# A change to a kernel

A Trainium2 kernel in raw Bass. Each change is traced through the code before it is run; then its result is given, and at the end why.

## The inputs

From the reference program:

~~~python
D_MODEL = 1024
BATCH = 1
SEQ = 256
DEPTH = 1
CHUNK = 64
PLE_DIM = 256
BRANCH_WIDTH = D_MODEL // 2
N_BRANCH = 4
SG_BLOCK = 128
SG_GROUPS = 4
SG_WIDTH = BRANCH_WIDTH
GLA_HEADS = 4
GLA_DK = 64
GLA_DV = BRANCH_WIDTH // GLA_HEADS
GLA_RANK = 16
GLA_TAU = 16.0
ATT_HEADS = 8
ATT_HD = BRANCH_WIDTH // ATT_HEADS
ATT_BAND = 9
MAX_REL = 256
REL_TABLE = CHUNK + MAX_REL
CONV_WIDTH = BRANCH_WIDTH
CONV_K = 31
D_FF = 4 * D_MODEL
EPS = 1e-6
NEG_INF = -1e30
IN_SPLITS = (SG_WIDTH, SG_WIDTH,
             GLA_HEADS * GLA_DK, GLA_HEADS * GLA_DK, GLA_HEADS * GLA_DV, GLA_HEADS * GLA_DV, GLA_RANK,
             ATT_HEADS * ATT_HD, ATT_HEADS * ATT_HD, ATT_HEADS * ATT_HD,
             CONV_WIDTH, CONV_WIDTH)
IN_COLS = 2 * SG_WIDTH + 2 * GLA_HEADS * GLA_DK + 2 * GLA_HEADS * GLA_DV + GLA_RANK + 3 * ATT_HEADS * ATT_HD + 2 * CONV_WIDTH
M_HEADS = 4
M_HEAD_DIM = 128
M_WIDTH = M_HEADS * M_HEAD_DIM
M_CONV = 4
M_CHUNK = 64
A_HEADS = 8
A_HEAD_DIM = 64
N_MOD = 6
def setup_inputs(seed=0):
    out = dict(first_inputs(seed))
    for name, value in second_inputs(seed + 1).items():
        if name != "x":
            out[name + "_2"] = value
    return out
def setup_inputs(seed=0):
    import zlib
    import numpy as np
    out = dict(_drawn_inputs(seed))
    spreads = {}
    factors = {'sg_ln_g': 4.262,
     'sg_ln_b': 8.0,
     'gla_b_a': 4.42,
     'gla_norm_g': 3.788,
     'conv_dw_b': 4.11,
     'conv_ln_g': 3.356,
     'conv_ln_b': 8.0,
     'b_gate': 8.0,
     'norm3_g': 8.0,
     'b_ple_gate': 8.0,
     'ada_b_2': 2.75,
     'norm1_g_2': 8.0,
     'norm2_g_2': 8.0,
     'normf_g_2': 26.611,
     'conv_b_2': 175.21,
     'm_norm_g_2': 31.552}
    for name, (base, spread) in spreads.items():
        noise = np.random.default_rng([zlib.crc32(name.encode()), seed]).standard_normal(out[name].shape)
        drawn = base * np.exp(spread * noise) if base else spread * noise
        out[name] = jnp.asarray(drawn.astype(out[name].dtype))
    for name, factor in factors.items():
        out[name] = (out[name] * factor).astype(out[name].dtype)
    return out
~~~

## The kernel

This version passes the check below. Parts that the changes do not touch are left out, as marked.

~~~python
from contextlib import ExitStack
import numpy as np
import concourse.bass as bass
from concourse import mybir
F32 = mybir.dt.float32
F32R = mybir.dt.float32r
I32 = mybir.dt.int32
ALU = mybir.AluOpType
ACT = mybir.ActivationFunctionType
AXX = mybir.AxisListType.X
D = 1024
T = 256
# ... lines 13 to 95 left out
    off, at = {}, 0
# ... lines 97 to 144 left out
LATE = 214
BETWEEN = {40: 3, 68: 7, 183: 5}
STEPS = {
    "r1": ([3], [4], [3, 5]),
    "xa": ([], [5, 6, 7, 9, 10], [5, 6, 7, 9]),
    "ga": ([12], [13], []),
# ... lines 151 to 159 stand in the diff
    "ada": ([], ADA, [58]),
    "sums": ([SUMS], [SUMS + 1, SUMS + 2], []),
    "r2": ([98], [96, 100, 101], [98]),
    "xb": ([], [173, 174, 175, 176, 177, 177], [174, 175, 176, 177]),
    "emb": ([], [165, 167, 169], [165, 167, 169]),
    "aw": ([173], [], []),
# ... lines 166 to 177 left out
    "mconv": ([], [*range(179, 188), 188, 188, 189], [182, 185, 188, 190]),
    "r4": ([232.5, 235], [], []),
    "x4": ([], [233, 234, 234, 234, 234, 234], [233, 234, 234, 235]),
    "zfin": ([], [235, 236, 237, 238], [236, 237]),
    "between": (list(BETWEEN), [], []),
}
# ... lines 184 to 190 stand in the diff
    def up(self, *name, by=1):
        self.n += by
        for each in (name if isinstance(name[0], tuple) else (name,)):
            self.value[each] = self.n
        return self.h, by
    def at(self, *name):
        return self.h, self.value[name] if self.fixed else 0
# ... lines 198 to 202 left out
    def wait_ge(self, h, value):
        if self.seen.get(h.name, 0) < value:
            self.seen[h.name] = value
            self.engine.wait_ge(h, value)
# ... lines 207 to 211 left out
def build(nc, A, out):
# ... lines 213 to 218 left out
    for name, after in STEPS.items():
# ... lines 220 to 228 left out
    with ctx:
# ... lines 230 to 253 left out
        nrm = sb("nrm", [128, 5 * T])
        acc, aw, std = nrm[:, 0:T], nrm[:, T:2 * T], nrm[:, 2 * T:3 * T]
        rbc, rbc2 = nrm[:, 3 * T:4 * T], nrm[:, 4 * T:5 * T]
        hv = [t512[i][:, j * T:(j + 1) * T] for i in range(2) for j in range(2)]
        banks = [ctx.enter_context(nc.psum_tensor(f"bank{i}", [128, 512], F32)) for i in range(8)]
        p1 = ExitStack()
        s1 = lambda name, shape, dt=F32: sb(name, shape, dt, p1)
# ... lines 261 to 263 left out
        TB = s1("TB", [128, 8, 384])
        bc1 = s1("bc1", [128, 1792])
        sgw = s1("sgw", [128, 4, 128])
        wa2 = s1("wa2", [16, 256])
# ... lines 268 to 270 left out
        gates = s1("gates", [128, 8, T])
        merged = s1("merged", [128, 8, T])
        u_t = merged[:, 0:4, :]
        vt = merged[:, 4:8, :].rearrange("p (a b) t -> p a (b t)", a=2)
        Yhi = [s1(f"Yhi{i}", [128, 4, T], F32R) for i in range(3)]
        Ylo = [s1(f"Ylo{i}", [128, 4, T], F32R) for i in range(3)]
        St = s1("St", [128, 4, 2, 128])
        Zhi, Zlo = (Yhi[1], Yhi[2]), (Ylo[1], Ylo[2])
        gk = s1("gk", [128, 2, 256])
        gv = s1("gv", [128, 2, 512])
        gq = s1("gq", [128, 2, T])
        gr = s1("gr", [128, 4, T])
        aT = nrm[:, 0:T]
        la = s1("la", [128, 2, 256])
        lb = s1("lb", [128, 2, 256])
        aq = s1("aq", [128, 4, T])
        ak = s1("ak", [128, 4, T])
        av = s1("av", [128, 2, 512])
        ypad = s1("ypad", [128, 4, 30 + T])
        cv = s1("cv", [128, 4, T])
        cg = s1("cg", [128, 4, T])
        dec = s1("dec", [128, 2, 4])
# ... lines 293 to 299 stand in the diff
        s2 = lambda name, shape, dt=F32: sb(name, shape, dt, p2)
        Fhi = s2("Fhi", [128, 32, T], F32R)
        Flo = s2("Flo", [128, 32, T], F32R)
        Bhi = s2("Bhi", [128, 2, T], F32R)
        arows = s2("arows", [128, 4, 768])
        s2("gap8", [128, 16])
# ... lines 306 to 316 left out
        aw2 = nrm[:, 0:2 * T]
# ... lines 318 to 373 left out
        def col(name, i=0, p=slice(0, 128)):
            return cols[p, COFF[name] + i:COFF[name] + i + 1]
        def mat(name, n=128):
            return mats[:, MATS[name]:MATS[name] + n]
        ident = mat("I")
        pairv = lambda b: b[:, :].rearrange("p (j t) -> p j t", j=2)
# ... lines 380 to 386 stand in the diff
        ar_in = signals("ar0 ar1 ar2 ar3")
        g1_in, cols_in, mats_in, bc1_in, sgw_in, wa2_in, tb_in, c_in, pos_in, pT_in, bc2_in, bg_in, stored = signals(
            "g1 cols_l mats_l bc1_l sgw_l wa2_l tb_l c_l pos_l pT_l bc2_l bg_l stored")
        hi, lo_v, mm, drained_s, drained_v = signals("hi lo_v mm drained_s drained_v")
        sq, added, summed, root, rstd = signals("sq added summed root rstd")
# ... lines 392 to 401 left out
        sg_v, sg_s, sg_pe = signals("sg_v sg_s sg_pe")
        gla_v, gla_s, gla_pe = signals("gla_v gla_s gla_pe")
        att_v, att_s, att_pe = signals("att_v att_s att_pe")
# ... lines 405 to 431 left out
        def drained(name, p):
            return (drained_s if drained_s.has(name, p) else drained_v).at(name, p)
        def sync_program(sp):
            w = Waiting(sp)
            def load_slab(s):
                if s >= NRAW:
                    w.wait_ge(*hi.at(s - NRAW))
                    w.wait_ge(*low(s - NRAW))
                sp.dma_start(raw[:, s % NRAW, :], A["stream"][s]).then_inc(*raw_in[s % NRAW].up(s, by=16))
            def fetch(n):
                if n < NADA:
                    if n >= 4:
                        w.wait_ge(*ada_v.at(n - 4))
                    else:
                        w.wait_ge(*gla_s.at("hi", 3))
                        w.wait_ge(*gla_v.at("lo", 3))
# ... lines 448 to 458 left out
            def rope():
                for n, p in enumerate(ROPE):
                    w.wait_ge(*drained("aqk", p))
# ... lines 462 to 469 left out
            for q, c in enumerate(XTILES):
                sp.dma_start(H[:, c, :], A["xT"][:, c, :]).then_inc(*x_in[q].up("in", by=16))
                load_slab(q)
            load_slab(3)
            sp.dma_start(cols[:, 8:NCOL], A["cols"][:, 8:NCOL]).then_inc(*cols_in.up("in", by=16))
            load_slab(4)
            load_slab(5)
            sp.dma_start(mats[:, :], A["mats"]).then_inc(*mats_in.up("in", by=16))
            load_slab(6)
            for name in NAMES:
                if name == "gt1":
                    w.wait_ge(*gla_pe.at("o", 1))
                    w.wait_ge(*gla_v.at("lo", 3))
# ... lines 483 to 487 left out
                if name == "gq":
                    sp.dma_start(TB[:, :, :], A["TB"]).then_inc(*tb_in.up("in", by=16))
                if name == "ff1":
                    w.wait_ge(*mm.at("wo", 3))
                    sp.dma_start(posi, A["pos"]).then_inc(*pos_in.up("in", by=16))
                    sp.dma_start(pT, A["pT"]).then_inc(*pT_in.up("in", by=16))
                if name == "mq0":
# ... lines 495 to 497 left out
                    sp.dma_start(bgates[:, :], A["cols"][0:8, at:at + 1].rearrange("c o -> o c").broadcast_to([128, 8]),
                                 allow_slow_non_contiguous=True
                                 ).then_inc(*bg_in.up("in", by=16))
                    sp.dma_start(bc2[:, :], A["bc2"]).then_inc(*bc2_in.up("in", by=16))
                for what, n in EVENTS[name]:
# ... lines 503 to 510 left out
                    if n == 7:
                        sp.dma_start(bc1[:, :], A["bc1"]).then_inc(*bc1_in.up("in", by=16))
                        sp.dma_start(sgw[:, :, :], A["sgw"]).then_inc(*sgw_in.up("in", by=16))
                        sp.dma_start(wa2[:, :], A["wa2"]).then_inc(*wa2_in.up("in", by=16))
            for h in range(2):
                for q in range(2):
                    at = slice(4 * q, 4 * q + 4)
                    w.wait_ge(*out_v.at(h, q))
                    sp.dma_start(out[:, at, TOK[h]], H[:, at, TOK[h]]).then_inc(*stored.up(h, q, by=16))
            w.wait_ge(*stored.at(1, 1))
        def tensor_program(pe):
# ... lines 522 to 532 left out
            def r1():
                w.wait_ge(*ones_v.at("set"))
                w.wait_ge(*added.at("r1", 4))
                for tt in range(2):
                    i = pe.matmul(banks[5][:, tt:tt + 1], t512[0][:, tt * 128:tt * 128 + 128], ones[:, 0:1],
                                  start=True, stop=True)
                i.then_inc(*summed.up("r1c"))
                pe.matmul(banks[3][:, 0:T], ones[:, :], t512[0][:, 0:T], start=True, stop=True
# ... lines 541 to 547 stand in the diff
                              ).then_inc(*conv_pe.up(tag))
                    yield
            def ga():
                w.wait_ge(*mats_in.at("in"))
                for tt in range(2):
                    w.wait_ge(*ga_s.at("rows", tt))
                    i = pe.transpose(banks[6][0:16, tt * 128:tt * 128 + 128], gat[:, tt, :], ident)
                i.then_inc(*gla_pe.up("ga"))
                yield
            def sg():
                for gp in range(2):
                    b = banks[(4, 7)[gp]]
                    w.wait_ge(*sgm_g.at("set"))
                    w.wait_ge(*sg_v.at("done", 1))
                    w.wait_ge(*drained("gv", 1))
# ... lines 563 to 569 left out
            def gla():
# ... lines 571 to 578 left out
                w.wait_ge(*gla_v.at("la"))
# ... lines 580 to 588 left out
                w.wait_ge(*drained("gv", 1))
                w.wait_ge(*gla_v.at("kd"))
                w.wait_ge(*gla_s.at("dec"))
                for c in range(4):
                    tt, ps = c // 2, slice(64 * (c % 2), 64 * (c % 2) + 64)
                    b = banks[(5, 6, 7, 4)[c]]
                    if c == 2:
                        w.wait_ge(*sg_v.at("add", 1, 1))
# ... lines 597 to 601 left out
                w.wait_ge(*drained("gq", 0))
                w.wait_ge(*gla_v.at("state", 3))
                for pr in range(2):
                    for c in range(4):
                        at = slice(pr * 256 + c * 64, pr * 256 + c * 64 + 64)
                        for hf in range(2):
                            hs = slice(64 * hf, 64 * hf + 64)
                            i = pe.matmul(banks[(6, 5)[hf]][:, at], St[hs, c, pr, :],
                                          gq[hs, pr, c * 64:(c + 1) * 64], start=True, stop=True)
                            if (pr, c) == (1, 3):
                                i.then_inc(*gla_pe.up("o", hf))
                yield
                for hf in range(2):
                    if hf:
                        w.wait_ge(*gla_s.at("root", 0))
                    w.wait_ge(*gla_s.at("sq", hf))
                    pe.matmul(banks[7][:, :], ones[:, :], scr[:, 0:512], start=True, stop=True
# ... lines 619 to 659 stand in the diff
                w.wait_ge(*ada_v.at(NADA - 1))
                w.wait_ge(*att_s.at("p", 3, 1))
                for j in range(6):
                    i = pe.transpose(banks[6 + j // 4][:, j % 4 * 128:j % 4 * 128 + 128],
                                     aacc[:, j * 128:j * 128 + 128], ident)
                i.then_inc(*ada_pe.up("turned"))
# ... lines 666 to 673 left out
            def normed():
                w.wait_ge(*added.at("A", 4))
                w.wait_ge(*drained("mq1", 1))
# ... lines 677 to 679 left out
            def ifg_task():
                w.wait_ge(*drained("mq1", 0))
# ... lines 682 to 688 left out
                for tt in range(2):
                    i = pe.transpose(b[:, 128 + tt * 128:256 + tt * 128], rc2[:, tt, :], ident)
                i.then_inc(*ifg_pe.up("rows"))
                yield
            def mlstm():
                for hp in range(2):
                    for i in range(2):
                        b = banks[3 + i]
                        w.wait_ge(*drained("mva", 1))
                        w.wait_ge(*drained("mvb", 1))
# ... lines 699 to 720 left out
                    for i in range(2):
# ... lines 722 to 724 left out
                        pe.matmul(b[:, 0:256], mv[:, 0, vs], Wt[:, i, 0:256], start=True, stop=False,
                                  skip_group_check=True)
                        pe.matmul(b[:, 128:256], mv[:, 1, vs], Wt[:, i, 256:384], start=False, stop=True,
                                  skip_group_check=True).then_inc(*ml_pe.up("h", hp, i))
# ... lines 729 to 736 left out
            def att2():
                for hp in range(4):
                    w.wait_ge(*rope_v.at("done", hp // 2))
                    w.wait_ge(*rope_v.at("done", 2 + hp // 2))
                    for hf in range(2):
                        hs = slice(64 * hf, 64 * hf + 64)
# ... lines 743 to 745 left out
                        pe.matmul(b[:, 0:128], a8[hs, hp, 0:128], a8[hs, 4 + hp, 0:128], start=True, stop=True)
                        pe.matmul(b[:, 128:384], a8[hs, hp, 128:256], a8[hs, 4 + hp, 0:256], start=True, stop=True
                                  ).then_inc(*att2_pe.up("s", hp, hf))
                    yield
                    for hf in range(2):
                        b, sp = banks[5 + hf], pbuf2[hf][0]
                        w.wait_ge(*att2_v.at("w", hp, hf))
                        for j in range(3):
                            i = pe.transpose(b[:, j * 128:(j + 1) * 128], sp[:, j * 128:(j + 1) * 128], ident)
                        i.then_inc(*att2_pe.up("t", hp, hf))
                    yield
                    w.wait_ge(*drained("av2", 1))
# ... lines 758 to 761 left out
                    for hf in range(2):
                        h, pt = 2 * hp + hf, pbuf2[hf][1]
                        o = banks[7][64 * hf:64 * hf + 64, 0:T]
                        w.wait_ge(*att2_s.at("p", hp, hf))
                        pe.matmul(o, av2[:, 0, h * 64:(h + 1) * 64], pt[:, 0:256], start=True, stop=False,
                                  skip_group_check=True)
                        pe.matmul(o[:, 128:256], av2[:, 1, h * 64:(h + 1) * 64], pt[:, 256:384], start=False,
                                  stop=True, skip_group_check=True).then_inc(*att2_pe.up("o", hp, hf))
# ... lines 770 to 777 left out
            tasks = {"between": between(), "ga": ga(), "r1": r1(), "r4": r4(), "conv": conv(), "sg": sg(), "gla": gla(), "att": att(), "sums": sums(), "r2": r2(),
                     "A": normed(), "aw": weighted(), "ifg": ifg_task(), "mlstm": mlstm(), "att2": att2()}
            def ready(name, k):
                if name in UNNORMED:
                    w.wait_ge(*xh_s.at(k))
                    w.wait_ge(*xh_v.at(k))
                    return Yhi[1 + k // 4][:, k % 4, :], Ylo[1 + k // 4][:, k % 4, :]
                if name == "br0":
                    w.wait_ge(*sg_s.at("hi", k // 2))
                    w.wait_ge(*sg_v.at("lo", k // 2))
                    return Yhi[0][:, k, :], Ylo[0][:, k, :]
                if name == "br1":
                    w.wait_ge(*gla_s.at("hi", k))
                    w.wait_ge(*gla_v.at("lo", k))
                    return Yhi[2][:, k, :], Ylo[2][:, k, :]
                if name == "br3":
                    w.wait_ge(*conv_s.at("hi", k))
# ... lines 795 to 802 stand in the diff
                    w.wait_ge(*merge_s.at(*of))
                    w.wait_ge(*merge_v.at("lo", *of))
                    return Zhi[k // 4][:, k % 4, :], Zlo[k // 4][:, k % 4, :]
                if name in ("ff1", "pg"):
                    of = {"ff1": "wo", "pg": "ff2"}[name]
                    w.wait_ge(*ga_s.at(of, k))
# ... lines 809 to 814 left out
                if name == "ple":
                    w.wait_ge(*emb_s.at("hi"))
                    w.wait_ge(*emb_v.at("lo"))
# ... lines 818 to 824 left out
                if name == "pa":
                    w.wait_ge(*att2_s.at("hi", k))
                    w.wait_ge(*att2_v.at("lo", k))
                    return Yahi[:, k, :], Yalo[:, k, :]
                if name == "pm":
                    w.wait_ge(*ml_s.at("hi", k))
                    w.wait_ge(*ml_v.at("lo", k))
                    return Ymhi[:, k, :], Ymlo[:, k, :]
                if name == "wo2":
                    w.wait_ge(*merge2_s.at(k // 2))
                    w.wait_ge(*merge2_v.at("lo", k // 2))
# ... lines 836 to 857 left out
            def bank(name, p):
                if (name, p) in ASIDE:
                    return banks[ASIDE[name, p]]
                if len(held) >= 3:
                    w.wait_ge(*drained(*held[-3]))
                held.append((name, p))
                return banks[(len(held) - 1) % 3]
            def weights(n=1):
                nonlocal u
                s, o = u // SLAB, u % SLAB
                if o == 0:
                    w.wait_ge(*hi.at(s))
# ... lines 870 to 877 left out
            def first_product(name):
# ... lines 879 to 882 left out
                for k in range(K):
# ... lines 884 to 888 left out
                    w.wait_ge(*(hi.at(s) if s else hi.at("half", k)))
# ... lines 890 to 907 left out
            for name in NAMES[1:]:
# ... lines 909 to 913 left out
                if kind == "T":
                    bs = [bank(name, tt) for tt in range(2)]
                    for k in range(K):
                        xh, xl = ready(name, k)
                        wh, wl = weights(PLAN[name][4] // 128)
                        if name in BESIDE:
                            first, n = BESIDE[name]
                            w.wait_ge(*hi.at(first))
# ... lines 922 to 937 left out
                for p in range(-(-m // 2)):
# ... lines 939 to 949 left out
                    for k in range(K):
                        xh, xl = ready(name, k)
                        for j in range(nt):
                            wh, wl = weights()
                            last = k == K - 1 and j == nt - 1
                            pe.matmul(os[j], wh, xl, start=k == 0 and (wide or j == 0), stop=False,
                                      skip_group_check=not wide)
                            pe.matmul(os[j], wl, xh, start=False, stop=False, skip_group_check=not wide)
                            i = pe.matmul(os[j], wh, xh, start=False, stop=k == K - 1 if wide else last,
                                          skip_group_check=not wide)
# ... lines 960 to 981 left out
        def vector_program(v):
# ... lines 983 to 1007 left out
            def reciprocal(tag, dst):
                w.wait_ge(*root.at(tag))
                v.reciprocal(dst, std).then_inc(*rstd.up(tag))
# ... lines 1011 to 1070 left out
            def conv():
# ... lines 1072 to 1093 left out
                for ct in range(4):
                    w.wait_ge(*conv_v.at("tap", 30, ct))
                    v.tensor_tensor(cv[:, ct, :], cv[:, ct, :], mu, ALU.subtract).then_inc(*conv_v.up("cent", ct))
# ... lines 1097 to 1103 left out
                v.reciprocal(rs, cg[:, 2, :]).then_inc(*conv_v.up("rs"))
# ... lines 1105 to 1108 left out
                for ct in range(4):
                    w.wait_ge(*conv_s.at("hi", ct))
                    v.tensor_tensor(Ylo[0][:, ct, :], ypad[:, ct, 0:T], Yhi[0][:, ct, :].bitcast(F32), ALU.subtract
                                    ).then_inc(*conv_v.up("lo", ct))
                    yield
            def sg():
                x, minus = [vt[:, tt, :] for tt in range(2)], stat[:, 12:14]
                w.wait_ge(*drained_s.at("v", 1))
                v.tensor_scalar(minus, stat[:, 0:2], -1.0 / 512, None, ALU.mult).then_inc(*sg_v.up("mean"))
                yield
                w.wait_ge(*sg_s.at("sd"))
                v.reciprocal(stat[:, 6:8], stat[:, 4:6]).then_inc(*sg_v.up("r"))
                w.wait_ge(*bc1_in.at("in"))
                for tt in range(2):
                    w.wait_ge(*sg_v.at("mean"))
                    v.scalar_tensor_tensor(out=x[tt], in0=x[tt], scalar=minus[:, tt:tt + 1], in1=bc1[:, 256:768],
                                           op0=ALU.add, op1=ALU.mult).then_inc(*sg_v.up("scaled", tt))
                    w.wait_ge(*sg_v.at("r"))
                    w.wait_ge(*sg_v.at("scaled", tt))
                    v.scalar_tensor_tensor(out=x[tt], in0=x[tt], scalar=stat[:, 6 + tt:7 + tt], in1=bc1[:, 768:1280],
                                           op0=ALU.mult, op1=ALU.add).then_inc(*sg_v.up("done", tt))
                    yield
                o = [scr[:, gp * 512:(gp + 1) * 512] for gp in range(2)]
                for gp in range(2):
                    w.wait_ge(*sg_pe.at(gp))
                    for n in range(2):
                        bv = banks[(4, 7)[gp]][:, :].rearrange("p (g n i) -> p g n i", g=2, n=2)[:, :, n, :]
                        ov = o[gp].rearrange("p (g n i) -> p g n i", g=2, n=2)[:, :, n, :]
                        bias = bc1[:, 1280 + gp * 256:1280 + gp * 256 + 256].rearrange("p (g i) -> p g i", g=2)
                        v.tensor_tensor(ov, bv, bias, ALU.add).then_inc(*sg_v.up("add", gp, n))
                    yield
                for gp in range(2):
                    w.wait_ge(*sg_v.at("add", gp, 1))
                    w.wait_ge(*drained("u", gp))
                    v.tensor_tensor(o[gp], o[gp], flat(u_t, gp), ALU.mult).then_inc(*sg_v.up("mul", gp))
                    yield
                for gp in range(2):
                    w.wait_ge(*sg_s.at("hi", gp))
                    v.tensor_tensor(flat(Ylo[0], gp), o[gp], flat(Yhi[0], gp).bitcast(F32), ALU.subtract
                                    ).then_inc(*sg_v.up("lo", gp))
# ... lines 1149 to 1153 left out
            def gla():
                w.wait_ge(*bc1_in.at("in"))
                w.wait_ge(*gla_pe.at("z"))
                for tt in range(2):
                    i = v.tensor_tensor(la[:, tt, :], banks[5][:, tt * 256:(tt + 1) * 256], bc1[:, 0:256], ALU.add)
                    i.then_inc(*gla_v.up("z", tt))
                yield
                w.wait_ge(*gla_s.at("abs"))
                w.wait_ge(*gla_v.at("z", 1))
                v.tensor_scalar(la[:, :, :], la[:, :, :], 0.0, None, ALU.min).then_inc(*gla_v.up("min"))
                yield
                w.wait_ge(*gla_v.at("min"))
                w.wait_ge(*gla_s.at("ln"))
                v.tensor_tensor(la[:, :, :], la[:, :, :], lb[:, :, :], ALU.subtract).then_inc(*gla_v.up("la"))
                yield
                w.wait_ge(*gla_s.at("x"))
                w.wait_ge(*drained("gk", 1))
                v.tensor_tensor(lb[:, :, :], lb[:, :, :], gk[:, :, :], ALU.mult).then_inc(*gla_v.up("kd"))
                yield
                for c in range(4):
                    b = banks[(5, 6, 7, 4)[c]]
                    w.wait_ge(*gla_pe.at("c", c))
                    if c:
                        w.wait_ge(*gla_s.at("dec"))
                        w.wait_ge(*gla_v.at("state", c - 1))
                    for pr in range(2):
                        for hf in range(2):
                            hs = slice(64 * hf, 64 * hf + 64)
# ... lines 1182 to 1187 left out
                    i.then_inc(*gla_v.up("state", c))
                    if c % 2:
                        yield
                for hf in range(2):
                    b, s, o = banks[(6, 5)[hf]], scr[:, 0:512], scr[:, 512:1024]
                    w.wait_ge(*gla_s.at("root", hf))
                    v.reciprocal(s, s).then_inc(*gla_v.up("r", hf))
                    w.wait_ge(*gla_v.at("r", hf))
                    v.tensor_tensor(o, b[:, :], s, ALU.mult).then_inc(*gla_v.up("o", hf))
                    w.wait_ge(*gla_v.at("o", hf))
                    w.wait_ge(*drained("gr", 1))
                    for pr in range(2):
                        h = 2 * pr + hf
                        v.scalar_tensor_tensor(out=gr[:, h, :], in0=o[:, pr * 256:(pr + 1) * 256],
                                               scalar=col("glag", h), in1=gr[:, h, :], op0=ALU.mult, op1=ALU.mult
                                               ).then_inc(*gla_v.up("w", h))
                    yield
                    for pr in range(2):
                        h = 2 * pr + hf
                        w.wait_ge(*gla_s.at("hi", h))
                        v.tensor_tensor(Ylo[2][:, h, :], gr[:, h, :], Yhi[2][:, h, :].bitcast(F32), ALU.subtract
                                        ).then_inc(*gla_v.up("lo", h))
                    yield
            def scores(hp, bank0, buf, st, bias, v_, s_, pe_, scale=None):
                for hf in range(2):
                    w.wait_ge(*pe_.at("s", hp, hf))
                    if hp:
                        w.wait_ge(*pe_.at("t", hp - 1, hf))
                    if scale is None:
                        i = v.tensor_tensor(buf[hf][0], banks[bank0 + hf][:, 0:384], bias(2 * hp + hf), ALU.add)
                    else:
                        i = v.scalar_tensor_tensor(out=buf[hf][0], in0=banks[bank0 + hf][:, 0:384], scalar=scale,
                                                   in1=bias(2 * hp + hf), op0=ALU.mult, op1=ALU.add)
                    i.then_inc(*v_.up("add", hp, hf))
                for hf in range(2):
                    w.wait_ge(*v_.at("add", hp, hf))
                    for j, x, y in TT:
                        v.tensor_reduce(st[:, 8 * hf + j:8 * hf + j + 1], buf[hf][0][:, x:y], AXX, ALU.max
                                        ).then_inc(*v_.up("max", hp, hf, j))
                for hf in range(2):
                    w.wait_ge(*v_.at("max", hp, hf, 1))
                    v.tensor_scalar(st[:, 8 * hf + 2:8 * hf + 4], st[:, 8 * hf:8 * hf + 2], -1.0, None, ALU.mult
                                    ).then_inc(*v_.up("n", hp, hf))
            def weigh(hp, buf, st, v_, s_):
                for hf in range(2):
                    w.wait_ge(*s_.at("x", hp, hf))
                    v.reciprocal(st[:, 8 * hf + 6:8 * hf + 8], st[:, 8 * hf + 4:8 * hf + 6]
                                 ).then_inc(*v_.up("r", hp, hf))
                for hf in range(2):
                    w.wait_ge(*v_.at("r", hp, hf))
                    for j, x, y in TT:
                        i = v.tensor_scalar(buf[hf][0][:, x:y], buf[hf][0][:, x:y],
                                            st[:, 8 * hf + 6 + j:8 * hf + 7 + j], None, ALU.mult)
# ... lines 1241 to 1254 stand in the diff
                    scores(hp, 5, pbuf2, stat3, lambda h: mat("CM", 384), att2_v, att2_s, att2_pe, 0.125)
                    yield
                    weigh(hp, pbuf2, stat3, att2_v, att2_s)
                    yield
                    w.wait_ge(*att2_s.at("hi", hp))
                    v.tensor_tensor(Yalo[:, hp, :], t512[1 - hp % 2][:, 0:T], Yahi[:, hp, :].bitcast(F32),
                                    ALU.subtract).then_inc(*att2_v.up("lo", hp))
# ... lines 1262 to 1304 left out
            def sums():
                w.wait_ge(*ada_pe.at("turned"))
# ... lines 1307 to 1391 left out
            def ifg_task():
# ... lines 1393 to 1398 left out
                v.tensor_tensor(lf[:, :, :], rcol[:, :, :], lf[:, :, :], ALU.subtract).then_inc(*ifg_v.up("lf"))
# ... lines 1400 to 1408 left out
                v.tensor_tensor(pick[:, :], ident[:, 0:4], ident[:, 32:36], ALU.add).then_inc(*ifg_v.up("pick"))
# ... lines 1410 to 1414 left out
            def mlstm():
# ... lines 1416 to 1423 left out
                for hp in range(2):
# ... lines 1425 to 1448 left out
                    for i in HF:
                        w.wait_ge(*ml_s.at("w", hp, i))
                        w.wait_ge(*ml_pe.at("qk", hp, i))
                        for j, x, y in TT:
                            k = v.scalar_tensor_tensor(out=Wp[:, i, x:y], in0=banks[3 + i][:, x:y], scalar=sc,
                                                       in1=Wt[:, i, x:y], op0=ALU.mult, op1=ALU.mult,
                                                       accum_out=mst[:, i, 8 + j:9 + j])
# ... lines 1456 to 1760 left out
                    v.tensor_tensor(Blo[:, :, :], pT, Bhi[:, :, :].bitcast(F32), ALU.subtract).then_inc(*emb_v.up("lo"))
# ... lines 1762 to 1785 left out
            def first_low(k):
                w.wait_ge(*x_in[(k > 0) + (k > 3)].at("in"))
                w.wait_ge(*xh_s.at(k))
                scaled_low(k % 4, col("n1g", k), Yhi[1 + k // 4], Ylo[1 + k // 4], k).then_inc(*xh_v.up(k))
            for q in range(2):
                first_low(q)
                c = slice(q * 512, q * 512 + 512)
                w.wait_ge(*hi.at("half", q))
# ... lines 1794 to 1822 left out
        def scalar_program(a):
            w = Waiting(a)
            highs = set()
            def high_part(s):
# ... lines 1827 to 1832 left out
                if name := beside(s):
                    x, y = narrow(name, s, raw[:, s % NRAW, :], joined[name][0])
                    a.activation(y, x, ACT.Copy).then_inc(*hi.up(s))
                    return
                a.activation(whi[:, s % NHL, :], raw[:, s % NRAW, :], ACT.Copy).then_inc(*hi.up(s))
            def square(tag, p, t):
                a.activation(t, H[:, 2 * p:2 * p + 2, :], ACT.Square).then_inc(*sq.up((tag, p)))
            def square_root(tag, b):
                w.wait_ge(*cols_in.at("in"))
                w.wait_ge(*summed.at(tag))
                a.activation(std, banks[b][:, 0:T], ACT.Sqrt, scale=1.0 / D, bias=col("eps")).then_inc(*root.up(tag))
            def split_x(m_, s_, hi_):
                for k in range(8):
                    w.wait_ge(*m_.at(k))
                    a.activation(hi_(k), hv[k % 4], ACT.Copy).then_inc(*s_.up(k))
                    if k % 2:
                        yield
            def split_shifted(shift, m_, s_):
                for k in range(8):
                    w.wait_ge(*m_.at(k))
                    a.activation(Ahi[:, k, :], hv[k % 4], ACT.Identity, bias=shift(k)).then_inc(*s_.up(k))
                    if k % 2:
                        yield
            def r1():
# ... lines 1857 to 1862 left out
                for p in range(2):
                    w.wait_ge(*rstd.at("r1c"))
                    w.wait_ge(*mm.at("v", p))
                    a.activation(vt[:, p, :], main["v", p][:, :], ACT.Gelu_apprx_tanh, scale=stat[:, 10 + p:11 + p],
                                 accum_out=stat[:, p:p + 1]).then_inc(*drained_s.up(("v", p)))
# ... lines 1868 to 1870 left out
            def conv():
                w.wait_ge(*conv_pe.at("mean"))
                a.activation(cg[:, 0, :], banks[3][:, 0:T], ACT.Copy, scale=1.0 / 512).then_inc(*conv_s.up("mu"))
# ... lines 1874 to 1881 left out
                for ct in range(4):
# ... lines 1883 to 1886 left out
                    a.activation(Yhi[0][:, ct, :], ypad[:, ct, 0:T], ACT.Copy).then_inc(*conv_s.up("hi", ct))
                    yield
            def sg():
                for tt in range(2):
                    w.wait_ge(*sg_v.at("mean"))
                    a.activation(scr[:, 512 * tt:512 * tt + 512], vt[:, tt, :], ACT.Square, bias=stat[:, 12 + tt:13 + tt],
                                 accum_out=stat[:, 2 + tt:3 + tt]).then_inc(*sg_s.up("sq", tt))
# ... lines 1894 to 1897 left out
                for gp in range(2):
                    w.wait_ge(*sg_v.at("mul", gp))
                    a.activation(flat(Yhi[0], gp), scr[:, gp * 512:(gp + 1) * 512], ACT.Copy
                                 ).then_inc(*sg_s.up("hi", gp))
                    yield
            def gla():
                w.wait_ge(*gla_v.at("z", 1))
# ... lines 1905 to 1907 left out
                a.activation(lb[:, :, :], lb[:, :, :], ACT.Exp, scale=-1.0).then_inc(*gla_s.up("exp"))
                yield
                w.wait_ge(*gla_s.at("exp"))
                a.activation(lb[:, :, :], lb[:, :, :], ACT.Ln, bias=1.0).then_inc(*gla_s.up("ln"))
                yield
                w.wait_ge(*gla_pe.at("U"))
                a.activation(lb[:, :, :], banks[5][:, :], ACT.Exp, scale=1.0 / 16).then_inc(*gla_s.up("x"))
                w.wait_ge(*gla_pe.at("IND"))
                a.activation(dec[:, :, :], banks[6][:, 0:8], ACT.Exp, scale=1.0 / 16).then_inc(*gla_s.up("dec"))
                yield
                for hf in range(2):
                    w.wait_ge(*gla_pe.at("o", hf))
                    w.wait_ge(*(gla_v.at("o", 0) if hf else sg_v.at("lo", 1)))
# ... lines 1921 to 1923 left out
                    a.activation(scr[:, 0:512], banks[7][:, :], ACT.Sqrt, scale=1.0 / 128, bias=col("eps")
                                 ).then_inc(*gla_s.up("root", hf))
                    yield
                    for pr in range(2):
                        h = 2 * pr + hf
                        w.wait_ge(*gla_v.at("w", h))
                        a.activation(Yhi[2][:, h, :], gr[:, h, :], ACT.Copy).then_inc(*gla_s.up("hi", h))
                    if hf:
                        yield
            def exps(hp, buf, st, v_, s_):
                for hf in range(2):
                    w.wait_ge(*v_.at("n", hp, hf))
                    for j, x, y in TT:
                        i = a.activation(buf[hf][0][:, x:y], buf[hf][0][:, x:y], ACT.Exp,
                                         bias=st[:, 8 * hf + 2 + j:8 * hf + 3 + j],
                                         accum_out=st[:, 8 * hf + 4 + j:8 * hf + 5 + j])
                    i.then_inc(*s_.up("x", hp, hf))
            def turned(hp, bank0, buf, s_, pe_):
                for hf in range(2):
                    w.wait_ge(*pe_.at("t", hp, hf))
                    if hp:
# ... lines 1945 to 1957 stand in the diff
                    exps(hp, pbuf2, stat3, att2_v, att2_s)
                    yield
                    turned(hp, 5, pbuf2, att2_s, att2_pe)
                    yield
                    t = t512[1 - hp % 2][:, 0:T]
                    if hp >= 2:
                        w.wait_ge(*att2_v.at("lo", hp - 2))
                    w.wait_ge(*att2_pe.at("o", hp, 1))
                    a.activation(t, banks[7][:, 0:T], ACT.Identity, bias=col("bav", hp)).then_inc(*att2_s.up("o", hp))
                    w.wait_ge(*att2_s.at("o", hp))
                    a.activation(Yahi[:, hp, :], t, ACT.Copy).then_inc(*att2_s.up("hi", hp))
                    yield
            def trig():
                for dst, shift, name in ((sinT, 0.0, "sin"), (cosT, float(np.float32(np.pi / 2)), "cos")):
                    w.wait_ge(*trig_v.at("angle", shift))
                    for q in range(4):
                        r = slice(32 * q, 32 * q + 32)
# ... lines 1975 to 2019 left out
            def ifg_task():
# ... lines 2021 to 2023 left out
                a.activation(lf[:, :, :], lf[:, :, :], ACT.Exp, scale=-1.0).then_inc(*ifg_s.up("exp"))
                yield
                w.wait_ge(*ifg_s.at("exp"))
                a.activation(lf[:, :, :], lf[:, :, :], ACT.Ln, bias=1.0).then_inc(*ifg_s.up("ln"))
                a.activation(onesr[:, :], ones[:, :], ACT.Copy).then_inc(*ifg_s.up("ones"))
                yield
                w.wait_ge(*ifg_pe.at("rows"))
                a.activation(rrow[:, :], banks[3][:, 128:384], ACT.Copy).then_inc(*ifg_s.up("rhi"))
                yield
            def mlstm():
                for hp in range(2):
# ... lines 2035 to 2039 left out
                    for i in range(2):
                        w.wait_ge(*ml_v.at("f", hp, i))
                        a.activation(mst[:, i, 6:8], mst[:, i, 4:6], ACT.Exp).then_inc(*ml_s.up("f", hp, i))
                    yield
                    for i in range(2):
                        w.wait_ge(*ml_pe.at("t", hp, i))
                        a.activation(Wt[:, i, :], banks[3 + i][:, 0:384], ACT.Copy).then_inc(*ml_s.up("p", hp, i))
# ... lines 2047 to 2050 left out
                    for i in range(2):
# ... lines 2052 to 2054 left out
                        a.activation(nhi[:, i, :], hsc[:, i, 0, :], ACT.Copy).then_inc(*ml_s.up("nhi", hp, i))
# ... lines 2056 to 2061 left out
                    for i in range(2):
                        h = 2 * hp + i
                        w.wait_ge(*ml_v.at("y", h))
                        a.activation(Ymhi[:, h, :], hsc[:, i, 1, :], ACT.Copy).then_inc(*ml_s.up("hi", h))
# ... lines 2066 to 2087 left out
            def zfin():
# ... lines 2089 to 2095 left out
                a.activation(flat(Uhi, 0), sg_[:, 0, :], ACT.Copy).then_inc(*xu_s.up(0))
# ... lines 2097 to 2100 left out
            def gain(tag, p, of):
                w.wait_ge(*(drained_v if tag == "wo" else res_v).at(tag, p))
                for k in (2 * p, 2 * p + 1):
                    a.activation(Ahi[:, k, :], H[:, k, :], ACT.Copy, scale=col(of, k)).then_inc(*ga_s.up((tag, k)))
            def ahead(tag, p, g, hi_):
# ... lines 2106 to 2108 left out
                for k in (2 * p, 2 * p + 1):
                    if (tag, p) == ("pg", 3):
                        w.wait_ge(*res_v.at(tag, p, k - 6))
                    a.activation(hi_[:, k, 0:T], H[:, k, :], ACT.Copy, scale=g(k)).then_inc(*ah_s.up((tag, k)))
            def shift(tag, src, hi_):
                for c in (T, T + 1):
                    a.activation(hi_[:, :, c], src, ACT.Copy).then_inc(*shift_s.up(tag, c))
# ... lines 2116 to 2452 left out
~~~

## The check

Each version is built for the chip and then run in the instruction-level simulator with its race detector on. The run must end, and the outputs must be finite and agree with the reference within bounds. A version can fail by a data race, a semaphore race, a deadlock, NaN or inf, wrong values, a read of memory that it has not written, or a refusal by the build. The simulator fills memory that was never written with NaN and refuses most reads of bytes that still belong to an earlier tile.

## Change 1, to the kernel above

~~~diff
--- before.py
+++ after.py
@@ -151,9 +151,9 @@
     "sg": ([15, 15], [9, 12, 13, 16, 17, 22, 24, 25, 26], [10, 23, 24]),
     "gla": ([19, 26, 28, 32, 34, 39], [20, 22, 24, 27, 29, 30, 36, 38, 41, 43],
             [20, 21, 22, 26, 33, 34, 37, 39, 42]),
-    "att": ([44, 49, 50.5, 50.5, 55, 56, 56, 61, 62.5, 62.5, 67, 68],
-            [n for h in range(4) for n in (45 + 6 * h, 47 + 6 * h, 51 + 6 * h)],
-            [n for h in range(4) for n in (45 + 6 * h, 49 + 6 * h, 50 + 6 * h)]),
+    "att": ([44, 50, 52.5, 52.5, 58, 60.5],
+            [45, 46, 48, 49, 54, 54, 55, 56, 57, 62],
+            [45, 46, 50, 52, 54, 55, 58, 60]),
     "conv": ([73, 78.5], [*(n for n in range(18, 70) if n not in (36, 41, 63, 64)), 72, 75, 76, 79, 80, 81, 82, 83],
              [73, 75, 78, 79, 80, 81, 82]),
     "trig": ([], [98, 100, 102, 104, 106, 108], [104, 110]),
@@ -184,7 +184,7 @@
 WARM = 11
 TOK = (slice(0, 128), slice(128, 256))
 XTILES = (slice(0, 1), slice(1, 4), slice(4, 8))
-TAPS = [3] * 13 + [4] * 2 + [5] * 3 + [3, 2] + [1] * 10 + [2] * 7 + [3] * 11
+TAPS = [3] * 13 + [4] * 2 + [5] * 3 + [3, 2] + [1] * 10 + [3, 4, 3, 3, 1, 1, 1, 1] + [3] * 10
 class Signal:
     def __init__(self, h):
         self.h, self.n, self.value, self.fixed = h, 0, {}, False
@@ -293,7 +293,7 @@
         stat = s1("stat", [128, 16])
         scr = s1("scr", [128, 1024])
         P1 = s1("P1", [128, 2, 384])
-        stat2 = s1("stat2", [128, 16])
+        stat2 = s1("stat2", [128, 2, 16])
         gat = s1("gat", [128, 2, 16])
         p1.close()
         p2 = ExitStack()
@@ -380,7 +380,7 @@
         flat = lambda t, p: t[:, 2 * p:2 * p + 2, :].rearrange("p a t -> p (a t)")
         half = lambda j: slice(j * T, (j + 1) * T)
         TT = ((0, 0, 128), (1, 128, 384))
-        pbuf = [(P1[:, 0, :], nrm[:, T:T + 384]), (P1[:, 1, :], nrm[:, T + 384:T + 768])]
+        heads = [[P1[:, 0, :], P1[:, 1, :]], [nrm[:, T:T + 384], nrm[:, T + 384:T + 768]]]
         pbuf2 = [(P3[:, 0, 0, :], P3[:, 0, 1, :]), (P3[:, 1, 0, :], P3[:, 1, 1, :])]
         raw_in = signals(" ".join(f"raw{i}" for i in range(NRAW)))
         x_in = signals("x0 x1 x2")
@@ -541,7 +541,7 @@
                           ).then_inc(*summed.up("r1"))
                 yield
             def conv():
-                w.wait_ge(*att_v.at("lo", 3))
+                w.wait_ge(*att_v.at("lo", 1))
                 for n, tag in enumerate(("mean", "var")):
                     w.wait_ge(*conv_v.at("sum", tag))
                     pe.matmul(banks[3][:, 0:T], ones[:, :], scr[:, n * 512:n * 512 + T], start=True, stop=True
@@ -619,41 +619,44 @@
                               ).then_inc(*gla_pe.up("n", hf))
                     yield
             def att():
-                for hp in range(4):
-                    for hf in range(2):
-                        hs = slice(64 * hf, 64 * hf + 64)
-                        b = banks[4 + hf]
-                        w.wait_ge(*drained("aq", hp // 2))
-                        w.wait_ge(*drained("ak", hp // 2))
-                        if hp:
-                            w.wait_ge(*att_v.at("add", hp - 1, hf))
-                        else:
-                            w.wait_ge(*sg_v.at("add", 0, 1))
-                            w.wait_ge(*gla_v.at("o", 1))
-                        pe.matmul(b[:, 0:128], aq[hs, hp, 0:128], ak[hs, hp, 0:128], start=True, stop=True)
-                        pe.matmul(b[:, 128:384], aq[hs, hp, 128:256], ak[hs, hp, 0:256], start=True, stop=True
-                                  ).then_inc(*att_pe.up("s", hp, hf))
-                    yield
-                    for hf in range(2):
-                        b, sp = banks[6 + hf], pbuf[hf][0]
-                        w.wait_ge(*att_v.at("w", hp, hf))
-                        if hp:
-                            w.wait_ge(*att_s.at("p", hp - 1, hf))
-                        for j in range(3):
-                            i = pe.transpose(b[:, j * 128:(j + 1) * 128], sp[:, j * 128:(j + 1) * 128], ident)
-                        i.then_inc(*att_pe.up("t", hp, hf))
+                w.wait_ge(*sg_v.at("add", 0, 1))
+                w.wait_ge(*gla_v.at("o", 1))
+                for g in range(2):
+                    w.wait_ge(*drained("aq", g))
+                    w.wait_ge(*drained("ak", g))
+                    for q in range(2):
+                        hp = 2 * g + q
+                        for hf in range(2):
+                            hs = slice(64 * hf, 64 * hf + 64)
+                            b = banks[4 + 2 * q + hf]
+                            if g:
+                                w.wait_ge(*att_s.at("p", hp - 2, hf))
+                            pe.matmul(b[:, 0:128], aq[hs, hp, 0:128], ak[hs, hp, 0:128], start=True, stop=True)
+                            pe.matmul(b[:, 128:384], aq[hs, hp, 128:256], ak[hs, hp, 0:256], start=True, stop=True
+                                      ).then_inc(*att_pe.up("s", hp, hf))
+                    yield
+                    for q in (1, 0):
+                        hp = 2 * g + q
+                        for hf in range(2):
+                            b, p = banks[4 + 2 * q + hf], heads[q][hf]
+                            w.wait_ge(*att_v.at("w", hp, hf))
+                            for j in range(3):
+                                i = pe.transpose(b[:, j * 128:(j + 1) * 128], p[:, j * 128:(j + 1) * 128], ident)
+                            i.then_inc(*att_pe.up("t", hp, hf))
                     yield
                     w.wait_ge(*drained("av", 1))
-                    if hp:
-                        w.wait_ge(*att_v.at("lo", hp - 1))
-                    for hf in range(2):
-                        h, pt = 2 * hp + hf, pbuf[hf][1]
-                        o = banks[3][64 * hf:64 * hf + 64, 0:T]
-                        w.wait_ge(*att_s.at("p", hp, hf))
-                        pe.matmul(o, av[:, 0, h * 64:(h + 1) * 64], pt[:, 0:256], start=True, stop=False,
-                                  skip_group_check=True)
-                        pe.matmul(o[:, 128:256], av[:, 1, h * 64:(h + 1) * 64], pt[:, 256:384], start=False,
-                                  stop=True, skip_group_check=True).then_inc(*att_pe.up("o", hp, hf))
+                    if g:
+                        w.wait_ge(*att_v.at("lo", 0))
+                    for q in (1, 0):
+                        hp = 2 * g + q
+                        for hf in range(2):
+                            h, pt = 2 * hp + hf, heads[q][hf]
+                            o = banks[3][64 * hf:64 * hf + 64, q * T:(q + 1) * T]
+                            w.wait_ge(*att_s.at("p", hp, hf))
+                            pe.matmul(o, av[:, 0, h * 64:(h + 1) * 64], pt[:, 0:256], start=True, stop=False,
+                                      skip_group_check=True)
+                            pe.matmul(o[:, 128:256], av[:, 1, h * 64:(h + 1) * 64], pt[:, 256:384], start=False,
+                                      stop=True, skip_group_check=True).then_inc(*att_pe.up("o", hp, hf))
                     yield
             def sums():
                 w.wait_ge(*mats_in.at("in"))
@@ -795,8 +798,8 @@
                     w.wait_ge(*conv_v.at("lo", k))
                     return Yhi[0][:, k, :], Ylo[0][:, k, :]
                 if name == "br2":
-                    w.wait_ge(*att_s.at("hi", k))
-                    w.wait_ge(*att_v.at("lo", k))
+                    w.wait_ge(*att_s.at("hi", k // 2))
+                    w.wait_ge(*att_v.at("lo", k // 2))
                     return Yhi[1][:, k, :], Ylo[1][:, k, :]
                 if name == "wo":
                     of = (3, k - 6) if k >= 6 else (k // 2,)
@@ -1241,14 +1244,41 @@
                     i.then_inc(*v_.up("w", hp, hf))
             def att():
                 w.wait_ge(*tbm_g.at("set"))
-                for hp in range(4):
-                    scores(hp, 4, pbuf, stat2, lambda h: TB[:, h, :], att_v, att_s, att_pe)
-                    yield
-                    weigh(hp, pbuf, stat2, att_v, att_s)
-                    yield
-                    w.wait_ge(*att_s.at("hi", hp))
-                    v.tensor_tensor(Ylo[1][:, hp, :], banks[3][:, 0:T], Yhi[1][:, hp, :].bitcast(F32), ALU.subtract
-                                    ).then_inc(*att_v.up("lo", hp))
+                for g in range(2):
+                    for q in range(2):
+                        hp, st = 2 * g + q, stat2[:, q, :]
+                        for hf in range(2):
+                            w.wait_ge(*att_pe.at("s", hp, hf))
+                            if g:
+                                w.wait_ge(*att_pe.at("o", hp - 2, hf))
+                            v.tensor_tensor(heads[q][hf], banks[4 + 2 * q + hf][:, 0:384], TB[:, 2 * hp + hf, :], ALU.add
+                                            ).then_inc(*att_v.up("add", hp, hf))
+                        for hf in range(2):
+                            w.wait_ge(*att_v.at("add", hp, hf))
+                            for j, x, y in TT:
+                                v.tensor_reduce(st[:, 8 * hf + j:8 * hf + j + 1], heads[q][hf][:, x:y], AXX, ALU.max
+                                                ).then_inc(*att_v.up("max", hp, hf, j))
+                        for hf in range(2):
+                            w.wait_ge(*att_v.at("max", hp, hf, 1))
+                            v.tensor_scalar(st[:, 8 * hf + 2:8 * hf + 4], st[:, 8 * hf:8 * hf + 2], -1.0, None, ALU.mult
+                                            ).then_inc(*att_v.up("n", hp, hf))
+                        yield
+                    for q in range(2):
+                        hp, st = 2 * g + q, stat2[:, q, :]
+                        for hf in range(2):
+                            w.wait_ge(*att_s.at("x", hp, hf))
+                            v.reciprocal(st[:, 8 * hf + 6:8 * hf + 8], st[:, 8 * hf + 4:8 * hf + 6]
+                                         ).then_inc(*att_v.up("r", hp, hf))
+                        for hf in range(2):
+                            w.wait_ge(*att_v.at("r", hp, hf))
+                            for j, x, y in TT:
+                                i = v.tensor_scalar(heads[q][hf][:, x:y], heads[q][hf][:, x:y],
+                                                    st[:, 8 * hf + 6 + j:8 * hf + 7 + j], None, ALU.mult)
+                            i.then_inc(*att_v.up("w", hp, hf))
+                        yield
+                    w.wait_ge(*att_s.at("hi", g))
+                    v.tensor_tensor(flat(Ylo[1], g), banks[3][:, :], flat(Yhi[1], g).bitcast(F32), ALU.subtract
+                                    ).then_inc(*att_v.up("lo", g))
                     yield
             def att2():
                 for hp in range(4):
@@ -1945,13 +1975,26 @@
                         w.wait_ge(*pe_.at("o", hp - 1, hf))
                     a.activation(buf[hf][1], banks[bank0 + hf][:, 0:384], ACT.Copy).then_inc(*s_.up("p", hp, hf))
             def att():
-                for hp in range(4):
-                    exps(hp, pbuf, stat2, att_v, att_s)
-                    yield
-                    turned(hp, 6, pbuf, att_s, att_pe)
-                    yield
-                    w.wait_ge(*att_pe.at("o", hp, 1))
-                    a.activation(Yhi[1][:, hp, :], banks[3][:, 0:T], ACT.Copy).then_inc(*att_s.up("hi", hp))
+                for g in range(2):
+                    for q in range(2):
+                        hp, st = 2 * g + q, stat2[:, q, :]
+                        for hf in range(2):
+                            w.wait_ge(*att_v.at("n", hp, hf))
+                            for j, x, y in TT:
+                                i = a.activation(heads[q][hf][:, x:y], heads[q][hf][:, x:y], ACT.Exp,
+                                                 bias=st[:, 8 * hf + 2 + j:8 * hf + 3 + j],
+                                                 accum_out=st[:, 8 * hf + 4 + j:8 * hf + 5 + j])
+                            i.then_inc(*att_s.up("x", hp, hf))
+                        yield
+                    for q in (1, 0):
+                        hp = 2 * g + q
+                        for hf in range(2):
+                            w.wait_ge(*att_pe.at("t", hp, hf))
+                            a.activation(heads[q][hf], banks[4 + 2 * q + hf][:, 0:384], ACT.Copy
+                                         ).then_inc(*att_s.up("p", hp, hf))
+                    yield
+                    w.wait_ge(*att_pe.at("o", 2 * g, 1))
+                    a.activation(flat(Yhi[1], g), banks[3][:, :], ACT.Copy).then_inc(*att_s.up("hi", g))
                     yield
             def att2():
                 for hp in range(4):
~~~

### Trace

1. The diff, in order.
   - `STEPS["att"]`: 6 PE, 10 Vector and 8 Scalar positions.
   - `TAPS`: tap counts per conv step.
   - `stat2`: [128, 16] becomes [128, 2, 16].
   - `pbuf` becomes `heads`, over `P1` and `nrm[:, T:T+768]`.
   - PE `conv` waits for `lo` 1.
   - PE `att`: two groups, scores and transposes both in banks 4 to 7, outputs across all of bank 3.
   - `ready("br2")` indexes `k // 2`.
   - Vector and Scalar `att` are rewritten in groups, with in-place buffers.

2. Step counts. PE yields three times per g, so 6, and the list has 6. Vector yields 2+2+1 per g, so 10, and the list has 10. Scalar yields 2+1+1 per g, so 8, and the list has 8.
   `TAPS` before: 13+2+3+2+10+7+11 = 48 entries, sum 39+8+15+5+10+14+33 = 124. After: 13+2+3+2+10+8+10 = 48 entries, sum 39+8+15+5+10+17+30 = 124 = 31 x 4. The conv range has 52-4 = 48 positions. Counts agree.

3. Sizes. `heads[1][1]` is `nrm[:, 640:1024]`, and nrm has 1280 columns. `stat2` grows by 64 bytes per partition. `st = stat2[:, q, :]` is 16 wide, highest slice end 8+8 = 16. `TB[:, 2*hp+hf]` reaches 7 of 8.

4. Are banks 4 to 7 free at g=0? Bank 4 was read by sg `add` 0,1 (waited) and by the gla state c=3, earlier on Vector than `o` 1 (waited). Banks 5 and 6 are read by gla `o` 1 and `o` 0, both covered. Bank 7 held sg gp=1, whose `add` 1,1 precedes gla c=2, and then the norm sums, read by Scalar at `root` 1. Vector waits for `root` 1 before `o` 1, so `gla_v.at("o", 1)` carries that read too.

5. One head by hand, hp=1, hf=0: bank 6, buffer `nrm[:, 256:640]`. PE writes `s`. Vector waits for `s`, adds TB into the buffer, then max, n. Scalar waits `n`, exponentiates in place and gives `x`. Vector waits `x`, takes reciprocals, waits `r`, scales, gives `w`. PE waits `w` and transposes into bank 6, whose scores Vector read before `w`. Scalar waits `t`, then copies bank 6 over the same buffer. `t` is on the last of three transposes, and the Trainium skill's TensorE page has matmuls completing in program order, so all reads of the buffer are finished. PE waits `p` and multiplies.

6. Reuse at g=1, hp=2: PE waits `p` 0,hf before rewriting banks 4 and 5; hp=3 waits `p` 1,hf for 6 and 7. Vector waits `o` hp-2,hf before rewriting the buffer. For stat2, the same `o` implies `p`, `t`, `w` and `x`, so the bias reads, reciprocals and scalings of the previous group are complete. Scalar's new accumulators wait `n` hp, which follows the old `r` and `w` on Vector. No stale reader remains.

7. Can `Waiting.seen` skip a needed wait? PE asks for `w` 1,0 before `w` 0,0, but Vector raises q=0 first, so the larger count includes it. Scalar raises `p` in order 1,0; 1,1; 0,0; 0,1, and PE outputs ask in that order. At g=1 scores ask for `p` 0,0 and 0,1 first, which are later than `p` 1,*. `hi` g waits `o` 2g,1, the last output raised in the group, so it covers both halves of bank 3.

8. Accumulation bits in bank 3. The order is q=1 then q=0. For hf=0, q=1, `start=True` writes columns 256:512 of partitions 0:64, then 384:512 accumulates. That group is complete before q=0 starts at 0:256. The new start clears bits for the whole bank on those quadrants but leaves data, as the skill's PSUM page states. q=0 then sets its own bits and adds on 128:256. q=1 sums stay. hf=1 uses other quadrants. The interleaving of hf therefore harms nothing.

9. Layout of the output. Tile 2g+q sits at columns q*256, and `flat(Yhi[1], g)` joins tiles 2g and 2g+1 in that order. Scalar copies 512 columns, Vector subtracts after `hi` g, PE waits `lo` 0 before rewriting bank 3, and conv waits `lo` 1. For `br2`, k=0,1 ask g=0 and k=2,3 ask g=1. Each name exists.

10. Deadlock by position. PE scores at 44, Vector 45, 46, Scalar exps 45, 46, Vector weigh 48, 49, PE transposes 50, Scalar copies 50, PE outputs 52.5 then scores 52.5, Scalar `hi` 52, Vector `lo` 54. Scalar 52 against PE 52.5 keeps the distance of the former 50 against 50.5. Group two: 52.5; 54, 55; 54, 55; 56, 57; 58; 58; 60.5; 60; 62. No engine needs a later item of its own queue within `att`.
   PE now needs `drained("aq", 1)` and `("ak", 1)` at 52.5 instead of 56. The product order is left out. `aq` and `ak` part 0 were needed at 44 and `av` 1 at 50.5, so part 1 within eight positions is plausible, not shown.

11. `sums` waits `att_s.at("p", 3, 1)` before transposing into banks 6 and 7. In the new order `p` 2,* comes later, but those are banks 4 and 5; hp=3 is exactly 6 and 7. Later users of banks 4 and 5 through `ASIDE` are left out.

12. Is `nrm[:, 256:1024]` taken too early? It overlaps `aw`, `std` and `rbc`. Vector now writes it at 46 (hp=1 `add`), where Scalar wrote it at 49 before. A drain reading `rbc` between 46 and 49 would be damaged. The drain lines are left out. The former write at 49 already destroyed these columns, and that version passes the check, which suggests that nothing after 49 needs what they held before. Open, with no printed line against it.

13. Yhi[1] tile 1 is written at Scalar 52 instead of 56, and tiles 2 and 3 at 60. It once held x for `UNNORMED`; Yhi[2], its partner for k 4 to 7, was overwritten by gla `hi` around 37 to 42, so products using the pair end before that.

14. Weighing. The riskiest new access is Scalar's copy of the transposed weights over the buffer that PE has just read; it is closed by `w.wait_ge(*att_pe.at("t", hp, hf))`, and the reuse by `att_pe.at("o", hp - 2, hf)`. The remaining doubts are the earlier use of nrm and of the second aq/ak pair, in unprinted lines. The forecast is a pass.

Verdict before the run: it passes the check (chance of passing: 80 in 100).

### Result

The version passed the check. It also gave the right result on a Trainium2 chip.

## Why change 1 passed

A near version deadlocked:

~~~text
DeadlockException: Deadlock detected!
simulate(): machine quiescent with 8 timeline(s) still parked — deadlock:
  Core 0: PE waits for DVE, DVE waits for PE.
  Core 0: PE is stuck at I-2748 (EventSemaphore, just before kernel.py:656): att_v (Sem172) is 49 and must be >= 50. DVE I-10003 (TensorTensor, kernel.py:1280) would add 1, but comes 9 instructions after I-9986, where DVE is stuck.
  Core 0: DVE is stuck at I-9986 (EventSemaphore, just before kernel.py:1598): mm (Sem127) is 64 and must be >= 65. PE I-2773 (Matmult, kernel.py:961) would add 1, but comes 21 instructions after I-2748, where PE is stuck; 243 more instructions would add to it.
[cut]
~~~

From that version to this one:

~~~diff
--- before.py
+++ after.py
@@ -647,5 +647,5 @@
                     w.wait_ge(*drained("av", 1))
                     if g:
-                        w.wait_ge(*att_v.at("lo", 1))
+                        w.wait_ge(*att_v.at("lo", 0))
                     for q in (1, 0):
                         hp = 2 * g + q
~~~

The place most easily broken is the PE wait before the second group's products into bank 3. Group 0's result in that bank is last read by Vector's subtraction, which raises `att_v.up("lo", g)` with g = 0. The passing code waits for exactly that: `if g: w.wait_ge(*att_v.at("lo", 0))`.

Each group adds 25 to `att_v`: 4 `add`, 8 `max`, 4 `n`, 4 `r`, 4 `w` and 1 `lo`. So `lo` 0 is 25 and `lo` 1 is 50.

The near version waited for `lo` 1 at the same point. Its message shows PE stuck with `att_v` at 49, needing 50, so every increment but the last had arrived. The missing one, DVE I-10003, follows `w.wait_ge(*att_s.at("hi", g))`. Scalar raises `hi` 1 only after `att_pe.at("o", 2 * g, 1)`, a product that PE issues after this very wait.

The message reports the cycle one stage earlier: DVE is stuck at I-9986 on `mm` 64, needing 65 from PE I-2773, also behind the PE wait. The deciding rule comes from the code: a queue may not wait for a value that depends on its own later instruction. Inside `att`, the other handoffs between engines of a score buffer or of banks 4 to 7 are closed by `s`, `n`, `x`, `w`, `t`, `p` and `o`, each awaited before the next write that depends on it.

The trace in hindsight. The forecast was right. Step 9 decided it with "PE waits `lo` 0 before rewriting bank 3", and step 10 placed the group order without a cycle inside `att`. Neither step counted `lo` 0 as 25 and `lo` 1 as 50. 

Steps 10, 11, 12 and 13 leaned on left-out lines: the product order behind the second `aq` and `ak` pair, the users in `ASIDE`, the readers of `rbc`, and the end of the unnormalised products. Step 10's "plausible, not shown" and step 12's "suggests" were guesses. The simulator pass settles these doubts for that run, and the chip gave the right result in its own run.

To carry over. When per-item steps are merged into groups, recompute the index of each wait that guards a group's reuse of a bank from the previous group, and check that the awaited value is raised by that previous group and does not depend on instructions behind the wait.
